# A change to a kernel

A Trainium2 kernel in raw Bass. Each change is traced through the code before it is run; then its result is given, and at the end why.

## The inputs

From the reference program:

~~~python
D_MODEL = 4096
BATCH = 1
SEQ = 256
DEPTH = 1
N_MIXERS = 2
N_ATTN_LAYERS = (DEPTH + N_MIXERS - 1) // N_MIXERS
N_POOL_LAYERS = DEPTH // N_MIXERS
HEAD_DIM = 128
N_HEADS = D_MODEL // HEAD_DIM
N_KV = 8
GROUP = N_HEADS // N_KV
Q_W = N_HEADS * HEAD_DIM
KV_W = N_KV * HEAD_DIM
ATTN_IN_W = 2 * Q_W + 2 * KV_W
WINDOW = 128
BLOCK = 128
ATTN_SCALE = HEAD_DIM ** -0.5
POOL_EXPAND = 2
POOL_W = POOL_EXPAND * D_MODEL
POOL_WINDOWS = (2, 4, 8, 16)
N_POOL_GROUPS = len(POOL_WINDOWS)
POOL_GW = POOL_W // N_POOL_GROUPS
PLE_DIM = 256
EPS = 1e-6
kernel_name = "hybrid_swa_pool_ple_encoder"
_drawn_inputs = setup_inputs
def setup_inputs(seed: int = 0) -> dict:
    key = jax.random.key(seed)
    ks = jax.random.split(key, 16)
    f32 = jnp.float32
    nrm = lambda k, shape, s: jax.random.normal(k, shape, f32) * s
    return {
        "x": nrm(ks[0], (BATCH, SEQ, D_MODEL), 1.0),
        "p": nrm(ks[1], (DEPTH, BATCH, SEQ, PLE_DIM), 1.0),
        "norm_g": 1.0 + nrm(ks[2], (DEPTH, D_MODEL), 0.02),
        "attn_w_in": nrm(ks[3], (N_ATTN_LAYERS, D_MODEL, ATTN_IN_W), D_MODEL ** -0.5),
        "attn_q_norm_g": 1.0 + nrm(ks[4], (N_ATTN_LAYERS, HEAD_DIM), 0.02),
        "attn_k_norm_g": 1.0 + nrm(ks[5], (N_ATTN_LAYERS, HEAD_DIM), 0.02),
        "attn_sink": nrm(ks[6], (N_ATTN_LAYERS, N_HEADS), 0.5),
        "attn_w_out": nrm(ks[7], (N_ATTN_LAYERS, Q_W, D_MODEL), Q_W ** -0.5),
        "pool_w_in": nrm(ks[8], (N_POOL_LAYERS, D_MODEL, 2 * POOL_W), D_MODEL ** -0.5),
        "pool_w_grp": nrm(ks[9], (N_POOL_LAYERS, N_POOL_GROUPS, POOL_GW, POOL_GW), POOL_GW ** -0.5),
        "pool_scale": 1.0 + nrm(ks[10], (N_POOL_LAYERS, POOL_W), 0.1),
        "pool_w_out": nrm(ks[11], (N_POOL_LAYERS, POOL_W, D_MODEL), POOL_W ** -0.5),
        "ple_norm_g": 1.0 + nrm(ks[12], (DEPTH, D_MODEL), 0.02),
        "ple_w_gate": nrm(ks[13], (DEPTH, D_MODEL, D_MODEL), D_MODEL ** -0.5),
        "ple_w_proj": nrm(ks[14], (DEPTH, PLE_DIM, D_MODEL), PLE_DIM ** -0.5),
    }
def setup_inputs(seed=0):
    import zlib
    import numpy as np
    out = dict(_drawn_inputs(seed))
    spreads = {}
    factors = {'norm_g': 8.0,
     'attn_q_norm_g': 8.0,
     'attn_k_norm_g': 8.0,
     'attn_sink': 5.96,
     'ple_norm_g': 64.0,
     'p': 3.717,
     'ple_w_gate': 5.554,
     'ple_w_proj': 3.706}
    for name, (base, spread) in spreads.items():
        noise = np.random.default_rng([zlib.crc32(name.encode()), seed]).standard_normal(out[name].shape)
        drawn = base * np.exp(spread * noise) if base else spread * noise
        out[name] = __import__('jax').numpy.asarray(drawn.astype(out[name].dtype))
    for name, factor in factors.items():
        out[name] = (out[name] * factor).astype(out[name].dtype)
    return out
~~~

## The kernel

This version passes the check below. Parts that the changes do not touch are left out, as marked.

~~~python
import concourse.bass as bass
from concourse import mybir
from contextlib import ExitStack
F32 = mybir.dt.float32
F32R = mybir.dt.float32r
I32 = mybir.dt.int32
ALU = mybir.AluOpType
ACT = mybir.ActivationFunctionType
X_AXIS = mybir.AxisListType.X
P = 128
SEQ = 256
D_MODEL = 4096
TOK = SEQ // P
KT = D_MODEL // P
N = 512
HEAD_DIM = 128
N_KV = 8
GROUP = 4
KV_W = N_KV * HEAD_DIM
Q_W = D_MODEL
PLE = 256
PLE_T = PLE // P
EPS = 1e-6
# ... lines 24 to 26 left out
HALVES = KT // 2
RING = 4
AHEAD = RING
G_K, G_V, G_Q0 = 0, 2, 4
G_Z = lambda c: 5 + 2 * c
G_OUT = G_Z(N_KV - 1) + 1
# ... lines 33 to 41 stand in the diff
        def sb(name, shape, dt=F32):
            return ctx.enter_context(nc.sbuf_tensor(name, shape, dt))
        def sem(name):
            return ctx.enter_context(nc.semaphore(name))
# ... lines 46 to 53 stand in the diff
        w_lo = sb("w_lo", [P, RING, 2 * N], F32R)
        kc_hi, kc_lo = sb("kc_hi", [P, SEQ], F32R), sb("kc_lo", [P, SEQ], F32R)
        vc_hi, vc_lo = sb("vc_hi", [P, TOK, HEAD_DIM], F32R), sb("vc_lo", [P, TOK, HEAD_DIM], F32R)
        qT_hi, qT_lo = sb("qT_hi", [P, TOK, GROUP * P], F32R), sb("qT_lo", [P, TOK, GROUP * P], F32R)
        PT_hi, PT_lo = sb("PT_hi", [P, TOK, GROUP * P], F32R), sb("PT_lo", [P, TOK, GROUP * P], F32R)
        pT_hi = qT_hi[:, 0, :].rearrange("q (j t) -> q j t", j=PLE_T)
        pT_lo = qT_lo[:, 0, :].rearrange("q (j t) -> q j t", j=PLE_T)
        arena = sb("arena", [P, 10240])
        def at(a, size):
            return arena[:, a:a + size]
        kT = at(0, 2048).rearrange("q (h s) -> q h s", h=N_KV)
        v_sb = at(2048, 2048).rearrange("q (t n) -> q t n", t=TOK)
        bias = at(4096, 1536).rearrange("q (h s) -> q h s", h=GROUP)
        S = at(5632, 1024).rearrange("q (h s) -> q h s", h=GROUP)
        squares = at(5632, 1024)
# ... lines 69 to 88 stand in the diff
        mhalf = sb("mhalf", [P, TOK * GROUP])
        half = sb("half", [P, GROUP])
        ssq = sb("ssq", [P, TOK * GROUP])
        rstd = sb("rstd", [P, TOK, GROUP])
        nm = sb("nm", [P, TOK, GROUP])
        sd = sb("sd", [P, TOK, GROUP])
        den = sb("den", [P, TOK, GROUP])
        rinv = sb("rinv", [P, TOK, GROUP])
        bank = [ctx.enter_context(nc.psum_tensor(f"bank{i}", [P, N], F32)) for i in range(8)]
        acc = [bank[0:2], bank[2:4]]
        raw_in = [sem(f"raw_in{i}") for i in range(RING)]
# ... lines 100 to 114 stand in the diff
        kv_hi, kv_lo = sem("kv_hi"), sem("kv_lo")
        scores_ps, scores_sb, rowmax, max_ready = (sem("scores_ps"), sem("scores_sb"), sem("rowmax"),
                                                   sem("max_ready"))
        sink_diff, exp_ready, probs_ready = sem("sink_diff"), sem("exp_ready"), sem("probs_ready")
        probs_tp, probs_hi, probs_lo = sem("probs_tp"), sem("probs_hi"), sem("probs_lo")
        den_sum, rinv_ready, o_ps, o_ready = sem("den_sum"), sem("rinv_ready"), sem("o_ps"), sem("o_ready")
        sg_ready, sz_tp, go_T = sem("sg_ready"), sem("sz_tp"), sem("go_T")
# ... lines 122 to 128 stand in the diff
        @block.sync
        def _(sp):
            def load(h, i, w, col):
                if not (isinstance(h, int) and h < RING):
                    sp.wait_ge(lo_done, h - (RING - 1))
                src = w[2 * P * i:2 * P * (i + 1), bass.ds(col, N)].rearrange("(a q) n -> q a n", q=P)
                dst = raw[:, i % RING, :].rearrange("q (a n) -> q a n", a=2)
                sp.dma_start(dst, src).then_inc(raw_in[i % RING], 16)
            def chunk(g, w, col):
# ... lines 138 to 146 stand in the diff
                load(i, i, w_in, Q_W)
                if i in x_after:
                    load_x(x_after[i])
                if i == 3:
                    load_x(3)
            with sp.Fori(1, G_Q0) as g:
                chunk(g, w_in, g * N + Q_W)
            chunk(G_Q0, w_in, 0)
            with sp.Fori(0, N_KV - 1) as c:
                chunk(c * 2 + G_Z(0), w_in, c * N + (Q_W + 2 * KV_W))
                chunk(c * 2 + (G_Z(0) + 1), w_in, c * N + N)
            chunk(G_Z(N_KV - 1), w_in, Q_W + 2 * KV_W + (N_KV - 1) * N)
            with sp.Fori(0, NOUT) as n:
                chunk(n + G_OUT, w_out, n * N)
            with sp.Fori(0, NOUT) as n:
                chunk(n + G_GATE, w_gate, n * N)
            for n in range(NOUT):
                sp.wait_ge(lo_done, G_PROJ * HALVES + n - (RING - 1))
                src = w_proj[:, n * N:(n + 1) * N].rearrange("(a q) n -> q a n", q=P)
                sp.dma_start(raw[:, n % RING, :].rearrange("q (a n) -> q a n", a=2), src)\
                  .then_inc(raw_in[n % RING], 16)
        @block.gpsimd
        def _(pool):
            pool.memset(ident[:, :], 0.0).then_inc(ident_zero, 1)
# ... lines 171 to 176 stand in the diff
            pool.wait_ge(dist_neg, 1)
            pool.affine_select(out=dist, in_=dist, compare_op=ALU.is_ge, fill=MASKED, base=P + WINDOW,
                               pattern=[[-1, 3 * P]], channel_multiplier=1).then_inc(dist_mask, 1)
            pool.wait_ge(dist_mask, 1)
            pool.affine_select(out=dist, in_=dist, compare_op=ALU.is_ge, fill=MASKED, base=WINDOW - P,
                               pattern=[[1, 3 * P]], channel_multiplier=-1).then_inc(dist_mask, 1)
            pool.wait_ge(dist_mask, 2)
            for h in range(GROUP):
# ... lines 185 to 191 stand in the diff
            for e in range(2):
                pool.wait_ge(qk_mean, e + 1)
                pool.tensor_tensor(rstd_flat, ssq[:, :], mhalf[:, :], ALU.pow).then_inc(qk_rstd, 1)
# ... lines 195 to 197 left out
            with pool.Fori(0, N_KV - 1) as c:
                group(c)
                pool.wait_ge(scores_sb, c * 2 + 2)
                pool.tensor_tensor(bias, bias, half[:, :].unsqueeze(2).to_broadcast([P, GROUP, 3 * P]), ALU.mult)\
                    .then_inc(bias_ready, 1)
            group(N_KV - 1)
            with pool.Fori(0, NOUT) as n:
                pool.wait_ge(acc_free, n + (G_OUT + 1))
# ... lines 206 to 211 stand in the diff
                act.wait_ge(raw_in[i % RING], g * (16 * HALVES // RING) + 16 * (i // RING + 1))
# ... lines 213 to 241 stand in the diff
                nc.scalar.activation(vc_hi[:, :, :], v_sb[:, :, bass.ds(c * HEAD_DIM, HEAD_DIM)], ACT.Copy)\
                  .then_inc(kv_hi, 1)
            def exps(c, b):
                act.wait_ge(max_ready, c * 2 + (b + 1))
                for h in range(GROUP):
                    nc.scalar.activation(S[:, h, :], S[:, h, :], ACT.Exp, bias=nm[:, b, h:h + 1],
                                         accum_out=den[:, b, h:h + 1])
                nc.scalar.activation(sd[:, b, :], sd[:, b, :], ACT.Exp).then_inc(exp_ready, 1)
            def probs_transposed(c, b):
                act.wait_ge(probs_tp, c * 2 + (b + 1))
                for s in range(TOK):
                    last = nc.scalar.activation(PT_hi[:, s, :], bank[4 + s][:, :], ACT.Copy)
                last.then_inc(probs_hi, 1)
            def outputs_transposed(c, b):
                act.wait_ge(o_ps, c * 2 + (b + 1))
                nc.scalar.activation(oT[:, b, :], bank[4][:, :], ACT.Copy).then_inc(o_ready, 1)
            def z_sigmoid(c):
                act.wait_ge(pe_half, (c * 2 + (G_Z(0) + 1)) * HALVES)
                for t in range(TOK):
                    last = nc.scalar.activation(sg[:, t, :], acc[1][t][:, :], ACT.Sigmoid, scale=r[:, t:t + 1])
                last.then_inc(sg_ready, 1)
            def convert_hi(phase, i, g_before, written, count):
                act.wait_ge(pe_half, g_before * HALVES + i + 1)
                act.wait_ge(written, count)
                nc.scalar.activation(aT_hi[:, 2 * i:2 * i + 2, :], nextT[:, 2 * i:2 * i + 2, :], ACT.Copy)\
                  .then_inc(conv_hi, 1)
            def x1_transposed(n):
                act.wait_ge(x1_tp, n + 1)
                for jj in range(4):
                    b = bank[4 + jj // 2][:, (jj % 2) * SEQ:(jj % 2 + 1) * SEQ]
                    last = nc.scalar.activation(nextT[:, bass.ds(n * 4 + jj, 1), :].rearrange("q a t -> q (a t)"), b,
                                                ACT.Copy, scale=g2T[:, bass.ds(n * 4 + jj, 1)])
                last.then_inc(x1_T, 1)
            def x1_squares(n):
                act.wait_ge(acc_free, n + (G_OUT + 1))
                for t in range(TOK):
                    last = nc.scalar.activation(junk[:, t, :], xres[:, t, :], ACT.Square,
                                                accum_out=ss1[:, t, bass.ds(n, 1)])
                last.then_inc(x1_sq, 1)
            def load_residual(n):
                if not (isinstance(n, int) and n == 0):
                    act.wait_ge(x1_sq, n)
                    act.wait_ge(x1_kept, n)
                act.dma_start(xres, x[:, bass.ds(n * N, N)].rearrange("(t q) n -> q t n", q=P)).then_inc(xres_in, 16)
            def gate_sigmoid(n, pair):
                act.wait_ge(pe_half, (n + (G_GATE + 1)) * HALVES)
                for t in range(TOK):
# ... lines 289 to 304 stand in the diff
                        act.wait_ge(acc_free, 4)
                        split_kv(0)
            def attention(c, i):
# ... lines 308 to 333 left out
            for i in range(HALVES):
                hi_half(G_Z(c), i)
                attention(c, i)
                if i >= AHEAD:
                    convert_hi(0, i - AHEAD, G_Z(c), go_T, (i - AHEAD) // 2 + 1)
# ... lines 339 to 345 stand in the diff
                elif i in (8, 9):
                    convert_hi(0, 6 + i, G_Z(c), go_T, N_KV)
                elif i == 10:
# ... lines 349 to 356 stand in the diff
                    if i == 7:
                        x1_transposed(n - 1)
                    elif i == 9:
# ... lines 360 to 363 left out
            with act.Fori(1, NOUT - 1) as n:
                out_chunk(n)
            n = NOUT - 1
            for i in range(HALVES):
# ... lines 368 to 374 left out
                if i >= AHEAD:
                    convert_hi(1, i - AHEAD, G_GATE - 1, x1_T, (i - AHEAD) // 2 + 1)
            for i in range(HALVES):
# ... lines 378 to 380 left out
                elif i == 7:
                    x1_transposed(NOUT - 1)
                elif i in (8, 9):
                    convert_hi(1, 6 + i, G_GATE - 1, x1_T, NOUT)
                elif i == 10:
                    x1_squares(NOUT - 1)
# ... lines 387 to 391 left out
            act.wait_ge(r_ready, 2)
            with act.Fori(0, NOUT // 2 - 1) as m:
                n = m * 2 + 1
                gate_chunk(n, 0)
                gate_chunk(n + 1, 1)
            gate_chunk(NOUT - 1, 0)
            def store(n):
                for t in range(TOK):
                    act.wait_ge(out_ready, TOK * n + t + 1)
                    act.dma_start(out[t * P:(t + 1) * P, n * N:(n + 1) * N], o_out[n % 2][:, t, :])\
                       .then_inc(out_stored[n % 2], 16)
            for n in range(NOUT):
                hi_half(G_PROJ, n)
                if n == 2:
                    gate_sigmoid(NOUT - 1, 1)
                if n >= AHEAD:
                    store(n - AHEAD)
            for n in range(NOUT - AHEAD, NOUT):
                store(n)
            for k in range(2):
                act.wait_ge(out_stored[k], 16 * NOUT)
        @block.vector
        def _(dve):
            def lo_half(g, i):
                dve.wait_ge(hi_done, g * HALVES + (i + 1))
                nc.vector.tensor_tensor(w_lo[:, i % RING, :], raw[:, i % RING, :],
                                        w_hi[:, i % RING, :].bitcast(F32), ALU.subtract).then_inc(lo_done, 1)
            dve.wait_ge(iota_ready, 1)
            nc.vector.tensor_copy(dist, dist_i).then_inc(dist_f, 1)
            dve.wait_ge(dist_f, 1)
# ... lines 422 to 451 stand in the diff
                    last = nc.vector.tensor_scalar(dsts[t], acc[pair][t][:, :], r[:, t:t + 1], None, ALU.mult)
                last.then_inc(acc_free, 1)
            def qk_squares(g):
                dve.wait_ge(acc_free, g + 1)
                flat = qk.rearrange("q t n -> q (t n)")
                nc.vector.tensor_tensor(squares, flat, flat, ALU.mult).then_inc(qk_sq, 1)
            def qk_sums(e, scale=1.0):
                dve.wait_ge(qk_sq, e + 1)
                nc.vector.tensor_reduce(ssq[:, :], squares.rearrange("q (h n) -> q h n", n=HEAD_DIM), X_AXIS,
                                        ALU.add).then_inc(qk_ss, 1)
                dve.wait_ge(qk_ss, e + 1)
                nc.vector.tensor_scalar(ssq[:, :], ssq[:, :], 1.0 / (HEAD_DIM * scale ** 2), EPS / scale ** 2, ALU.mult,
                                        ALU.add)\
                  .then_inc(qk_mean, 1)
            def split_kv(c):
                dve.wait_ge(kv_hi, c + 1)
                nc.vector.tensor_tensor(kc_lo[:, :], kT[:, bass.ds(c, 1), :].rearrange("q a s -> q (a s)"),
# ... lines 469 to 487 stand in the diff
                            qk.rearrange("q t (h n) -> q (t h) n", n=HEAD_DIM),
                            rstd[:, :, :].rearrange("q t h -> q (t h)").unsqueeze(2)
                                .to_broadcast([P, TOK * GROUP, HEAD_DIM]), ALU.mult).then_inc(k_normed, 1)
                    elif i == 8 and g == 4:
                        split_kv(0)
# ... lines 493 to 499 stand in the diff
                dve.wait_ge(scores_ps, c * 2 + (b + 1))
                if b == 0:
# ... lines 502 to 505 left out
                for h in range(GROUP):
                    ps = bank[6 + h // 2][:, (h % 2) * SEQ:(h % 2 + 1) * SEQ]
                    last = nc.vector.scalar_tensor_tensor(S[:, h, :], ps, rstd[:, b, h:h + 1],
                                                          bias[:, h, P * (1 - b):P * (1 - b) + SEQ], ALU.mult, ALU.add)
                last.then_inc(scores_sb, 1)
            def maxima(c, b):
                k = c * 2 + (b + 1)
                dve.wait_ge(scores_sb, k)
                nc.vector.tensor_reduce(nm[:, b, :], S, X_AXIS, ALU.max, negate=True).then_inc(rowmax, 1)
# ... lines 515 to 518 left out
                nc.vector.tensor_tensor(sd[:, b, :], nm[:, b, :], sinks, ALU.subtract).then_inc(max_ready, 1)
            def normalize(c, b):
                k = c * 2 + (b + 1)
                dve.wait_ge(exp_ready, k)
                nc.vector.tensor_tensor(den[:, b, :], den[:, b, :], sd[:, b, :], ALU.add).then_inc(den_sum, 1)
# ... lines 524 to 558 left out
            def gating(c, i):
                if i == 0:
                    probs_lo_part(c, 1)
                elif i == 3:
# ... lines 563 to 566 left out
                    last.then_inc(acc_free, 1)
                elif i == 6:
                    dve.wait_ge(sz_tp, c + 1)
                    dve.wait_ge(o_ready, c * 2 + 2)
                    for jj in range(2):
                        heads = oT.rearrange("q b (h n) -> q h b n", h=GROUP)[:, 2 * jj:2 * jj + 2]
                        last = nc.vector.tensor_tensor(
                            nextT[:, bass.ds(c * 4 + 2 * jj, 2), :].rearrange("q h (b n) -> q h b n", b=TOK),
                            bank[4 + jj][:, :].rearrange("q (h b n) -> q h b n", h=2, b=TOK), heads, ALU.mult)
                    last.then_inc(go_T, 1)
            def convert_lo(k, i):
                dve.wait_ge(conv_hi, k)
                nc.vector.tensor_tensor(aT_lo[:, 2 * i:2 * i + 2, :], nextT[:, 2 * i:2 * i + 2, :],
                                        aT_hi[:, 2 * i:2 * i + 2, :].bitcast(F32), ALU.subtract).then_inc(conv_lo, 1)
# ... lines 581 to 590 left out
            for i in range(HALVES):
                lo_half(G_Z(c), i)
                attention(c, i)
                if i >= AHEAD:
                    convert_lo(i - AHEAD + 1, i - AHEAD)
            for i in range(HALVES):
# ... lines 597 to 599 left out
                    convert_lo(13 + i, 12 + i)
                elif i in (8, 9):
# ... lines 602 to 608 stand in the diff
                dve.wait_ge(xres_in, n * 16 + 16)
                for t in range(TOK):
                    last = nc.vector.tensor_tensor(xres[:, t, :], acc[pair][t][:, :], xres[:, t, :], ALU.add)
                last.then_inc(acc_free, 1)
            with dve.Fori(0, NOUT // 2 - 1) as m:
# ... lines 614 to 619 left out
            for i in range(HALVES):
                lo_half(G_OUT + NOUT - 1, i)
                if i == 2:
                    residual(NOUT - 2, 0)
                if i >= AHEAD:
                    convert_lo(HALVES + i - AHEAD + 1, i - AHEAD)
            for i in range(HALVES):
# ... lines 627 to 629 left out
                if i == 2:
                    residual(NOUT - 1, 1)
# ... lines 632 to 638 stand in the diff
                    convert_lo(HALVES + 7 + i, 6 + i)
# ... lines 640 to 667 stand in the diff
                for jj in range(2):
                    whi = w_hi[:, i % RING, jj * N:(jj + 1) * N]
                    wlo = w_lo[:, i % RING, jj * N:(jj + 1) * N]
                    for t in range(TOK):
                        ahi, alo = hi_of(jj, t), lo_of(jj, t)
                        nc.tensor.matmul(outs[t][:, :], ahi, wlo, start=first and jj == 0, stop=False)
                        nc.tensor.matmul(outs[t][:, :], ahi, whi, start=False, stop=False)
                        last = nc.tensor.matmul(outs[t][:, :], alo, whi, start=False, stop=final and jj == 1)
                last.then_inc(pe_half, 1)
            def half(g, i, pair):
                pe.wait_ge(lo_done, g * HALVES + (i + 1))
                products(acc[pair], lambda jj, t: aT_hi[:, 2 * i + jj, t * P:(t + 1) * P],
                         lambda jj, t: aT_lo[:, 2 * i + jj, t * P:(t + 1) * P], i, i == 0, i == HALVES - 1)
            def transpose_tokens(src, banks, done):
                for t in range(TOK):
                    for h in range(GROUP):
                        last = nc.tensor.transpose(banks[t][:, h * P:(h + 1) * P], src[:, t, h * P:(h + 1) * P],
                                                   ident[:, :])
                last.then_inc(done, 1)
            def transpose_columns(src, banks, done):
                for j in range(4):
                    for t in range(TOK):
# ... lines 690 to 724 stand in the diff
                        transpose_tokens(qk, bank[4:6], qk_tp)
            def scores(c, b):
# ... lines 727 to 731 left out
                for h in range(GROUP):
                    ps = bank[6 + h // 2][:, (h % 2) * SEQ:(h % 2 + 1) * SEQ]
                    qhi, qlo = qT_hi[:, b, h * P:(h + 1) * P], qT_lo[:, b, h * P:(h + 1) * P]
# ... lines 735 to 738 left out
            def transpose_probs(c, b):
# ... lines 740 to 742 left out
                for s in range(TOK):
                    for h in range(GROUP):
                        last = nc.tensor.transpose(bank[4 + s][:, h * P:(h + 1) * P], S[:, h, s * P:(s + 1) * P],
                                                   ident[:, :])
                last.then_inc(probs_tp, 1)
            def head_values(c, b):
                pe.wait_ge(probs_lo, c * 2 + (b + 1))
                for s in range(TOK):
                    nc.tensor.matmul(bank[4][:, :], vc_hi[:, s, :], PT_lo[:, s, :], start=(s == 0), stop=False)
# ... lines 752 to 755 left out
            def attention(c, i):
                if i == 1:
                    pe.wait_ge(acc_free, c * 2 + G_Z(0))
# ... lines 759 to 771 left out
            def gating(c, i):
                if i == 3:
                    pe.wait_ge(acc_free, c * 2 + (G_Z(0) + 1))
                    pe.wait_ge(o_ready, c * 2 + 2)
                    transpose_columns(sg, bank[4:6], sz_tp)
            with pe.Fori(0, N_KV - 1) as c:
                g = c * 2 + G_Z(0)
                pe.wait_ge(acc_free, g - 1)
# ... lines 780 to 782 left out
                pe.wait_ge(acc_free, g)
# ... lines 784 to 787 left out
            pe.wait_ge(acc_free, G_Z(c) - 1)
# ... lines 789 to 791 left out
            pe.wait_ge(acc_free, G_OUT - 1)
            for i in range(HALVES):
# ... lines 794 to 806 stand in the diff
            with pe.Fori(0, NOUT // 2 - 1) as m:
                n = m * 2 + 1
                for k in range(2):
                    pe.wait_ge(acc_free, n + (G_OUT + k - 1))
# ... lines 811 to 814 left out
            pe.wait_ge(acc_free, G_GATE - 2)
            for i in range(HALVES):
                half(G_GATE - 1, i, 1)
                if i == 4:
                    x1_transpose(NOUT - 2)
            pe.wait_ge(acc_free, G_GATE - 1)
            for i in range(HALVES):
                pe.wait_ge(conv_lo, HALVES + i + 1)
                half(G_GATE, i, 0)
                if i == 4:
                    x1_transpose(NOUT - 1)
            with pe.Fori(0, NOUT // 2 - 1) as m:
                n = m * 2 + 1
                for k in range(2):
                    pe.wait_ge(acc_free, n + (G_GATE + k - 1))
                    for i in range(HALVES):
                        half(n + (G_GATE + k), i, (1 + k) % 2)
            pe.wait_ge(acc_free, G_PROJ - 2)
            for i in range(HALVES):
                half(G_PROJ - 1, i, 1)
            pe.wait_ge(pT_split, 1)
            for n in range(NOUT):
                pe.wait_ge(lo_done, G_PROJ * HALVES + n + 1)
                if n < 2:
# ... lines 839 to 861 stand in the diff
~~~

## The check

Each version is built for the chip and then run in the instruction-level simulator with its race detector on. The run must end, and the outputs must be finite and agree with the reference within bounds. A version can fail by a data race, a semaphore race, a deadlock, NaN or inf, wrong values, a read of memory that it has not written, or a refusal by the build. The simulator fills memory that was never written with NaN and refuses most reads of bytes that still belong to an earlier tile.

## Change 1, to the kernel above

~~~diff
--- before.py
+++ after.py
@@ -33,9 +33,9 @@
 G_GATE = G_OUT + D_MODEL // N
 G_PROJ = G_GATE + D_MODEL // N
 NOUT = D_MODEL // N
-def encoder_layer(nc, x, p, norm_g, w_in, q_g, k_g, sink, w_out, ple_g, w_gate, w_proj, out):
+SQUARE_STEPS = (6, 8, 9, 11, 12, 14, 15)
+def encoder_layer(nc, x, xT, pT, norm_gT, w_in, q_gT, k_gT, sink, w_out, ple_gT, w_gate, w_proj, out):
     x = x[0]
-    p = p[0, 0]
     w_in, w_out, w_gate, w_proj, out = w_in[0], w_out[0], w_gate[0], w_proj[0], out[0]
     ctx = ExitStack()
     with ctx:
@@ -46,8 +46,7 @@
         aT_hi = sb("aT_hi", [P, KT, SEQ], F32R)
         aT_lo = sb("aT_lo", [P, KT, SEQ], F32R)
         stage = sb("stage", [P, KT * SEQ])
-        x_in = stage[:, :].rearrange("q (t n) -> q t n", t=TOK)
-        gates = x_in
+        gates = stage[:, :].rearrange("q (t n) -> q t n", t=TOK)
         nextT = stage[:, :].rearrange("q (j t) -> q j t", t=SEQ)
         raw = sb("raw", [P, RING, 2 * N])
         w_hi = sb("w_hi", [P, RING, 2 * N], F32R)
@@ -69,20 +68,20 @@
         qk = at(6656, 1024).rearrange("q (t n) -> q t n", t=TOK)
         sg = qk
         oT = at(7680, 1024).rearrange("q (b n) -> q b n", b=TOK)
-        vecs = at(8704, P)
+        xT_sq = [at(2048 * k, 2048).rearrange("q (j t) -> q j t", t=SEQ) for k in range(2)]
+        sq_sum = at(5632, 1024).rearrange("q (j t) -> q j t", t=SEQ)
         dist_i = at(8832, 384).bitcast(I32)
         dist = at(9216, 384)
         x1 = at(0, 8192).rearrange("q (t n) -> q t n", t=TOK)
         xres = at(8192, 1024).rearrange("q (t n) -> q t n", t=TOK)
-        p_in = at(9216, TOK * PLE).rearrange("q (t n) -> q t n", t=TOK)
+        p_in = at(9216, PLE_T * SEQ).rearrange("q (j t) -> q j t", j=PLE_T)
         junk = at(9216, 1024).rearrange("q (t n) -> q t n", t=TOK)
         o_out = [at(8192 + 1024 * k, 1024).rearrange("q (t n) -> q t n", t=TOK) for k in range(2)]
         ident = sb("ident", [P, P])
-        NV = 2 * KT + 2
-        vecT = sb("vecT", [P, NV])
-        g1T, g2T, qgT, kgT = vecT[:, 0:KT], vecT[:, KT:2 * KT], vecT[:, 2 * KT:2 * KT + 1], vecT[:, 2 * KT + 1:NV]
+        g1T, g2T = sb("g1T", [P, KT]), sb("g2T", [P, KT])
+        qgT, kgT = sb("qgT", [P, 1]), sb("kgT", [P, 1])
+        ones = sb("ones", [P, 1])
         nsink = sb("nsink", [P, N_KV * GROUP])
-        ss0 = sb("ss0", [P, TOK, 4])
         ss1 = sb("ss1", [P, TOK, NOUT])
         ssr = sb("ssr", [P, TOK])
         r = sb("r", [P, TOK])
@@ -100,15 +99,15 @@
         hi_done, lo_done = sem("hi_done"), sem("lo_done")
         pe_half = sem("pe_half")
         acc_free = sem("acc_free")
-        x_landed = [sem(f"x_landed{i}") for i in range(8)]
+        x_landed = [sem(f"x_landed{i}") for i in range(KT // 4)]
         vec_landed, sink_landed = sem("vec_landed"), sem("sink_landed")
         ident_zero, ident_ready = sem("ident_zero"), sem("ident_ready")
         iota_ready, dist_f, dist_neg = sem("iota_ready"), sem("dist_f"), sem("dist_neg")
         dist_mask, bias_ready = sem("dist_mask"), sem("bias_ready")
         exponent_ready = sem("exponent_ready")
-        vec_tp, vec_ready, nsink_ready = sem("vec_tp"), sem("vec_ready"), sem("nsink_ready")
-        xT_ps, xT_hi, xT_lo = sem("xT_ps"), sem("xT_hi"), sem("xT_lo")
-        ss0_part, ss_sum, mean_ready, r_ready = sem("ss0_part"), sem("ss_sum"), sem("mean_ready"), sem("r_ready")
+        nsink_ready = sem("nsink_ready")
+        xT_hi, xT_lo = sem("xT_hi"), sem("xT_lo")
+        sq_ready, sq_added, sq_total, ss_sum, mean_ready, r_ready = sem("sq_ready"), sem("sq_added"), sem("sq_total"), sem("ss_sum"), sem("mean_ready"), sem("r_ready")
         qk_sb, qk_sq, qk_ss, qk_mean, qk_rstd = (sem("qk_sb"), sem("qk_sq"), sem("qk_ss"), sem("qk_mean"),
                                                  sem("qk_rstd"))
         k_normed, qk_tp, qk_T, qT_split = sem("k_normed"), sem("qk_tp"), sem("qk_T"), sem("qT_split")
@@ -122,7 +121,8 @@
         conv_hi, conv_lo = sem("conv_hi"), sem("conv_lo")
         xres_in, x1_kept, x1_tp, x1_T, x1_sq = (sem("xres_in"), sem("x1_kept"), sem("x1_tp"), sem("x1_T"),
                                                 sem("x1_sq"))
-        p_landed, p_tp, pT_top, pT_split = sem("p_landed"), sem("p_tp"), sem("pT_top"), sem("pT_split")
+        p_landed, pT_top, pT_split = sem("p_landed"), sem("pT_top"), sem("pT_split")
+        proj_0 = sem("proj_0")
         gated_proj, out_ready = sem("gated_proj"), sem("out_ready")
         out_stored = [sem(f"out_stored{k}") for k in range(2)]
         block = ctx.enter_context(nc.Block())
@@ -138,9 +138,8 @@
                 for i in range(HALVES):
                     load(g * HALVES + i, i, w, col)
             def load_x(k):
-                cols = slice(k * N, (k + 1) * N)
-                sp.dma_start(x_in[:, :, cols], x[:, cols].rearrange("(t q) n -> q t n", q=P))\
-                  .then_inc(x_landed[k], 16)
+                src = xT[4 * P * k:4 * P * (k + 1), :].rearrange("(j q) t -> q j t", q=P)
+                sp.dma_start(nextT[:, 4 * k:4 * k + 4, :], src).then_inc(x_landed[k], 16)
             x_after = {1: 1, 3: 2, 5: 4, 7: 5, 9: 6, 11: 7}
             load_x(0)
             for i in range(HALVES):
@@ -171,6 +170,7 @@
             pool.wait_ge(ident_zero, 1)
             pool.affine_select(out=ident[:, :], in_=ident[:, :], compare_op=ALU.not_equal, fill=1.0, base=0,
                                pattern=[[-1, P]], channel_multiplier=1).then_inc(ident_ready, 1)
+            pool.memset(ones[:, :], 1.0).then_inc(exponent_ready, 1)
             pool.memset(half[:, :], 0.5).then_inc(exponent_ready, 1)
             pool.memset(mhalf[:, :], -0.5).then_inc(exponent_ready, 1)
             pool.iota(dist_i, pattern=[[-1, 3 * P]], base=P, channel_multiplier=1).then_inc(iota_ready, 1)
@@ -185,7 +185,7 @@
                 last = pool.tensor_scalar(bias[:, h, :], dist, 2.0 ** (-8.0 * (h + 1) / (N_KV * GROUP)), None,
                                           ALU.mult)
             last.then_inc(bias_ready, 1)
-            pool.wait_ge(exponent_ready, 2)
+            pool.wait_ge(exponent_ready, 3)
             rstd_flat = rstd[:, :, :].rearrange("q t h -> q (t h)")
             pool.wait_ge(mean_ready, 1)
             pool.tensor_tensor(r[:, :], ssr[:, :], mhalf[:, 0:TOK], ALU.pow).then_inc(r_ready, 1)
@@ -206,6 +206,10 @@
                 pool.tensor_copy(x1[:, :, bass.ds(n * N, N)], xres).then_inc(x1_kept, 1)
             pool.wait_ge(mean_ready, 2)
             pool.tensor_tensor(r[:, :], ssr[:, :], mhalf[:, 0:TOK], ALU.pow).then_inc(r_ready, 1)
+            for n in range(NOUT - 1):
+                pool.wait_ge(gated_proj, TOK * (n + 1))
+                pool.tensor_tensor(o_out[n % 2], o_out[n % 2], x1[:, :, n * N:(n + 1) * N], ALU.add)\
+                    .then_inc(out_ready, TOK)
         @block.scalar
         def _(act):
             def hi_half(g, i):
@@ -213,29 +217,31 @@
                 if not (isinstance(g, int) and g == 0 and i < RING):
                     act.wait_ge(pe_half, g * HALVES + (i - RING + 1))
                 nc.scalar.activation(w_hi[:, i % RING, :], raw[:, i % RING, :], ACT.Copy).then_inc(hi_done, 1)
-            for row, src in ((0, norm_g), (KT, ple_g)):
-                act.dma_start(vecs[row:row + KT, :], src[0, :].rearrange("(j q) -> j q", q=P)).then_inc(vec_landed, 16)
-            for row, src in ((2 * KT, q_g), (2 * KT + 1, k_g)):
-                act.dma_start(vecs[row:row + 1, :], src[0:1, :]).then_inc(vec_landed, 16)
+            for dst, src in ((g1T, norm_gT), (g2T, ple_gT), (qgT, q_gT), (kgT, k_gT)):
+                act.dma_start(dst[:, :], src).then_inc(vec_landed, 16)
             act.dma_start(nsink[:, :], sink[0, :].partition_broadcast(P)).then_inc(sink_landed, 16)
             def xT_hi_pair(i):
-                act.wait_ge(xT_ps, i + 1)
+                act.wait_ge(x_landed[i // 2], 16)
                 for jj in range(2):
                     j = 2 * i + jj
-                    last = nc.scalar.activation(aT_hi[:, j, :], bank[4 + i % 4][:, jj * SEQ:(jj + 1) * SEQ],
-                                                ACT.Copy, scale=g1T[:, j:j + 1])
+                    last = nc.scalar.activation(aT_hi[:, j, :], nextT[:, j, :], ACT.Copy, scale=g1T[:, j:j + 1])
                 last.then_inc(xT_hi, 1)
+            def x_squares(m):
+                act.wait_ge(x_landed[2 * m + 1], 16)
+                if m >= 2:
+                    act.wait_ge(sq_added, 2 * (m - 1) - 1)
+                nc.scalar.activation(xT_sq[m % 2], nextT[:, 8 * m:8 * m + 8, :], ACT.Square).then_inc(sq_ready, 1)
             def k_transposed(e):
                 act.wait_ge(qk_tp, e + 1)
                 for t in range(TOK):
                     last = nc.scalar.activation(kT[:, 4 * e:4 * e + 4, t * P:(t + 1) * P],
                                                 bank[4 + t][:, :].rearrange("q (h n) -> q h n", h=GROUP),
-                                                ACT.Copy, scale=kgT)
+                                                ACT.Copy, scale=kgT[:, :])
                 last.then_inc(qk_T, 1)
             def q_transposed(c):
                 act.wait_ge(qk_tp, c + 3)
                 for t in range(TOK):
-                    last = nc.scalar.activation(qT_hi[:, t, :], bank[4 + t][:, :], ACT.Copy, scale=qgT)
+                    last = nc.scalar.activation(qT_hi[:, t, :], bank[4 + t][:, :], ACT.Copy, scale=qgT[:, :])
                 last.then_inc(qk_T, 1)
             def split_kv(c):
                 nc.scalar.activation(kc_hi[:, :], kT[:, bass.ds(c, 1), :].rearrange("q a s -> q (a s)"), ACT.Copy)
@@ -289,16 +295,16 @@
                     last = nc.scalar.activation(gates[:, t, bass.ds(n * N, N)], acc[pair][t][:, :], ACT.Sigmoid,
                                                 scale=r[:, t:t + 1])
                 last.then_inc(acc_free, 1)
-            act.wait_ge(vec_tp, 1)
-            nc.scalar.activation(vecT[:, :], bank[7][:, 0:NV], ACT.Copy).then_inc(vec_ready, 1)
-            act.wait_ge(vec_ready, 1)
+            act.wait_ge(vec_landed, 64)
             for i in range(HALVES):
                 xT_hi_pair(i)
                 hi_half(0, i)
+                if i in (4, 7, 10, 13):
+                    x_squares((i - 4) // 3)
             for g in (1, 2, 3, 4):
                 for i in range(HALVES):
                     hi_half(g, i)
-                    if i == 7 and g <= 2:
+                    if i == 8 and g <= 2:
                         k_transposed(g - 1)
                     elif i == 7 and g == 4:
                         act.wait_ge(qk_T, 2)
@@ -339,7 +345,7 @@
             for i in range(HALVES):
                 hi_half(G_OUT, i)
                 if i == 0:
-                    act.dma_start(p_in, p.rearrange("(t q) n -> q t n", q=P)).then_inc(p_landed, 16)
+                    act.dma_start(p_in, pT.rearrange("(j q) t -> q j t", q=P)).then_inc(p_landed, 16)
                 gating(c, i)
                 if i < 2:
                     convert_hi(0, 12 + i, G_Z(c), go_T, (12 + i) // 2 + 1)
@@ -349,8 +355,8 @@
                     act.wait_ge(go_T, N_KV)
                     load_residual(0)
                 elif i == 11:
-                    act.wait_ge(p_tp, 1)
-                    nc.scalar.activation(qT_hi[:, 0, :], bank[6][:, :], ACT.Copy).then_inc(pT_top, 1)
+                    act.wait_ge(p_landed, 16)
+                    nc.scalar.activation(pT_hi, p_in, ACT.Copy).then_inc(pT_top, 1)
             def out_chunk(n):
                 for i in range(HALVES):
                     hi_half(n + G_OUT, i)
@@ -422,30 +428,26 @@
             nc.vector.scalar_tensor_tensor(dist, dist, -1.0, dist, ALU.mult, ALU.min).then_inc(dist_neg, 1)
             dve.wait_ge(sink_landed, 16)
             nc.vector.tensor_scalar(nsink[:, :], nsink[:, :], -1.0, None, ALU.mult).then_inc(nsink_ready, 1)
-            dve.wait_ge(vec_ready, 1)
+            dve.wait_ge(vec_landed, 64)
+            def add_squares(k):
+                m = (k + 1) // 2
+                dve.wait_ge(sq_ready, m + 1)
+                if k == 0:
+                    a, b = xT_sq[0][:, 0:4, :], xT_sq[0][:, 4:8, :]
+                else:
+                    dve.wait_ge(sq_added, k)
+                    a, b = sq_sum, xT_sq[m % 2][:, 4 * (1 - k % 2):4 * (1 - k % 2) + 4, :]
+                nc.vector.tensor_tensor(sq_sum, a, b, ALU.add).then_inc(sq_added, 1)
             for i in range(HALVES):
                 dve.wait_ge(xT_hi, i + 1)
                 for jj in range(2):
                     j = 2 * i + jj
-                    last = nc.vector.scalar_tensor_tensor(aT_lo[:, j, :], bank[4 + i % 4][:, jj * SEQ:(jj + 1) * SEQ],
-                                                          g1T[:, j:j + 1], aT_hi[:, j, :].bitcast(F32), ALU.mult,
-                                                          ALU.subtract)
+                    last = nc.vector.scalar_tensor_tensor(aT_lo[:, j, :], nextT[:, j, :], g1T[:, j:j + 1],
+                                                          aT_hi[:, j, :].bitcast(F32), ALU.mult, ALU.subtract)
                 last.then_inc(xT_lo, 1)
                 lo_half(0, i)
-                if i % 2 == 1:
-                    t, k = (i // 2) % 2, i // 4
-                    dve.wait_ge(x_landed[2 * k], 16)
-                    dve.wait_ge(x_landed[2 * k + 1], 16)
-                    if i > 1:
-                        dve.wait_ge(ss0_part, i // 2)
-                    xs = x_in[:, t, k * 1024:(k + 1) * 1024]
-                    nc.vector.scalar_tensor_tensor(squares, xs, 1.0, xs, ALU.mult, ALU.mult,
-                                                   accum_out=ss0[:, t, k:k + 1]).then_inc(ss0_part, 1)
-            dve.wait_ge(ss0_part, 8)
-            nc.vector.tensor_reduce(ssr[:, :], ss0[:, :, :], X_AXIS, ALU.add).then_inc(ss_sum, 1)
-            dve.wait_ge(ss_sum, 1)
-            nc.vector.tensor_scalar(ssr[:, :], ssr[:, :], 1.0 / D_MODEL, EPS, ALU.mult, ALU.add)\
-              .then_inc(mean_ready, 1)
+                if i in SQUARE_STEPS:
+                    add_squares(SQUARE_STEPS.index(i))
             def evacuate(g, pair, dsts):
                 dve.wait_ge(pe_half, g * HALVES + HALVES)
                 for t in range(TOK):
@@ -469,19 +471,24 @@
                                         kc_hi[:, :].bitcast(F32), ALU.subtract)
                 nc.vector.tensor_tensor(vc_lo[:, :, :], v_sb[:, :, bass.ds(c * HEAD_DIM, HEAD_DIM)],
                                         vc_hi[:, :, :].bitcast(F32), ALU.subtract).then_inc(kv_lo, 1)
-            dve.wait_ge(r_ready, 1)
             for g in (1, 2, 3, 4):
                 for i in range(HALVES):
                     lo_half(g, i)
                     e = g - 1
-                    if i == 2 and g <= 2:
+                    if i == 1 and g == 1:
+                        dve.wait_ge(sq_total, 1)
+                        nc.vector.tensor_scalar(ssr[:, :], bank[6][:, 0:TOK], 1.0 / D_MODEL, EPS, ALU.mult, ALU.add)\
+                          .then_inc(mean_ready, 1)
+                    elif i == 3 and g == 1:
+                        dve.wait_ge(r_ready, 1)
+                    if i == 3 and g <= 2:
                         evacuate(e, e % 2, [qk[:, t, :] for t in range(TOK)])
-                    elif i == 2:
+                    elif i == 3:
                         evacuate(e, e % 2, [v_sb[:, t, (e - 2) * N:(e - 1) * N] for t in range(TOK)])
-                    elif i == 3 and g <= 2:
+                    elif i == 4 and g <= 2:
                         qk_squares(e)
                         qk_sums(e)
-                    elif i == 5 and g <= 2:
+                    elif i == 6 and g <= 2:
                         dve.wait_ge(qk_rstd, e + 1)
                         nc.vector.tensor_tensor(
                             qk.rearrange("q t (h n) -> q (t h) n", n=HEAD_DIM),
@@ -493,7 +500,7 @@
             def q_lo(c):
                 dve.wait_ge(qk_T, c + 3)
                 for t in range(TOK):
-                    last = nc.vector.scalar_tensor_tensor(qT_lo[:, t, :], bank[4 + t][:, :], qgT,
+                    last = nc.vector.scalar_tensor_tensor(qT_lo[:, t, :], bank[4 + t][:, :], qgT[:, :],
                                                           qT_hi[:, t, :].bitcast(F32), ALU.mult, ALU.subtract)
                 last.then_inc(qT_split, 1)
             def score_rows(c, b):
@@ -602,7 +609,7 @@
                     convert_lo(7 + i, 6 + i)
                 elif i == 12:
                     dve.wait_ge(pT_top, 1)
-                    nc.vector.tensor_tensor(qT_lo[:, 0, :], bank[6][:, :], qT_hi[:, 0, :].bitcast(F32), ALU.subtract)\
+                    nc.vector.tensor_tensor(pT_lo, p_in, pT_hi.bitcast(F32), ALU.subtract)\
                       .then_inc(pT_split, 1)
             def residual(n, pair):
                 dve.wait_ge(pe_half, (n + (G_OUT + 1)) * HALVES)
@@ -632,7 +639,7 @@
                 elif i == 12:
                     dve.wait_ge(x1_sq, NOUT)
                     nc.vector.tensor_reduce(ssr[:, :], ss1[:, :, :], X_AXIS, ALU.add).then_inc(ss_sum, 1)
-                    dve.wait_ge(ss_sum, 2)
+                    dve.wait_ge(ss_sum, 1)
                     nc.vector.tensor_scalar(ssr[:, :], ssr[:, :], 1.0 / D_MODEL, EPS, ALU.mult, ALU.add)\
                       .then_inc(mean_ready, 1)
                 if i in (8, 9):
@@ -640,28 +647,35 @@
             with dve.Fori(1, NOUT) as n:
                 for i in range(HALVES):
                     lo_half(n + G_GATE, i)
-            def output(n):
-                cols = slice(n * N, (n + 1) * N)
+            def gate_projection(n):
                 dve.wait_ge(pe_half, G_PROJ * HALVES + n + 1)
-                if n == NOUT - 1:
-                    dve.wait_ge(acc_free, G_PROJ)
                 if n >= 2:
                     dve.wait_ge(out_stored[n % 2], 16 * TOK * (n // 2))
                 for t in range(TOK):
-                    nc.vector.tensor_tensor(o_out[n % 2][:, t, :], acc[n % 2][t][:, :], gates[:, t, cols], ALU.mult)\
-                      .then_inc(gated_proj, 1)
-                for t in range(TOK):
+                    nc.vector.tensor_tensor(o_out[n % 2][:, t, :], acc[n % 2][t][:, :],
+                                            gates[:, t, n * N:(n + 1) * N], ALU.mult).then_inc(gated_proj, 1)
+            def last_output(n):
+                dve.wait_ge(acc_free, G_PROJ)
+                dve.wait_ge(out_stored[n % 2], 16 * TOK * (n // 2))
+                for t in range(TOK):
+                    if t == 0:
+                        dve.wait_ge(proj_0, 1)
+                    else:
+                        dve.wait_ge(pe_half, G_PROJ * HALVES + n + 1)
+                    nc.vector.tensor_tensor(o_out[n % 2][:, t, :], acc[n % 2][t][:, :],
+                                            gates[:, t, n * N:(n + 1) * N], ALU.mult).then_inc(gated_proj, 1)
                     dve.wait_ge(gated_proj, TOK * n + t + 1)
-                    nc.vector.tensor_tensor(o_out[n % 2][:, t, :], o_out[n % 2][:, t, :], x1[:, t, cols], ALU.add)\
-                      .then_inc(out_ready, 1)
-            dve.wait_ge(x1_kept, NOUT)
+                    nc.vector.tensor_tensor(o_out[n % 2][:, t, :], o_out[n % 2][:, t, :], x1[:, t, n * N:(n + 1) * N],
+                                            ALU.add).then_inc(out_ready, 1)
             dve.wait_ge(acc_free, G_PROJ - 1)
             for n in range(NOUT):
                 lo_half(G_PROJ, n)
                 if n >= AHEAD - 1:
-                    output(n - (AHEAD - 1))
-            for n in range(NOUT - (AHEAD - 1), NOUT):
-                output(n)
+                    gate_projection(n - (AHEAD - 1))
+            for n in range(NOUT - (AHEAD - 1), NOUT - 1):
+                gate_projection(n)
+            dve.wait_ge(x1_kept, NOUT)
+            last_output(NOUT - 1)
         @block.tensor
         def _(pe):
             def products(outs, hi_of, lo_of, i, first, final):
@@ -690,35 +704,22 @@
                         last = nc.tensor.transpose(banks[j // 2][:, (j % 2) * SEQ + t * P:(j % 2) * SEQ + (t + 1) * P],
                                                    src[:, t, j * P:(j + 1) * P], ident[:, :])
                 last.then_inc(done, 1)
-            def x_pair(i):
-                if i % 2 == 0:
-                    pe.wait_ge(x_landed[i // 2], 16)
-                if i == 3:
-                    pe.wait_ge(vec_ready, 1)
-                if i >= 4:
-                    pe.wait_ge(xT_lo, i - 3)
-                for jj in range(2):
-                    j = 2 * i + jj
-                    for t in range(TOK):
-                        last = nc.tensor.transpose(bank[4 + i % 4][:, jj * SEQ + t * P:jj * SEQ + (t + 1) * P],
-                                                   x_in[:, t, j * P:(j + 1) * P], ident[:, :])
-                last.then_inc(xT_ps, 1)
-            pe.wait_ge(ident_ready, 1)
-            pe.wait_ge(vec_landed, 64)
-            nc.tensor.transpose(bank[7][:, 0:NV], vecs[0:NV, :], ident[0:NV, 0:NV]).then_inc(vec_tp, 1)
-            for i in range(4):
-                x_pair(i)
             for i in range(HALVES):
                 pe.wait_ge(xT_lo, i + 1)
                 half(0, i, 0)
-                if i + 4 < HALVES:
-                    x_pair(i + 4)
+            pe.wait_ge(exponent_ready, 1)
+            pe.wait_ge(sq_added, 7)
+            for t in range(TOK):
+                for j in range(4):
+                    last = nc.tensor.matmul(bank[6][:, t:t + 1], sq_sum[:, j, t * P:(t + 1) * P], ones[:, :],
+                                            start=(j == 0), stop=(j == 3))
+            last.then_inc(sq_total, 1)
             for g in (1, 2, 3, 4):
                 if g >= 2:
                     pe.wait_ge(acc_free, g - 1)
                 for i in range(HALVES):
                     half(g, i, g % 2)
-                    if i == 4 and g <= 2:
+                    if i == 5 and g <= 2:
                         pe.wait_ge(k_normed, g)
                         if g == 2:
                             pe.wait_ge(qk_T, 1)
@@ -794,13 +795,6 @@
                 pe.wait_ge(conv_lo, i + 1)
                 half(G_OUT, i, 0)
                 gating(c, i)
-                if i == 8:
-                    pe.wait_ge(p_landed, 16)
-                    for j in range(PLE_T):
-                        for t in range(TOK):
-                            last = nc.tensor.transpose(bank[6][:, j * SEQ + t * P:j * SEQ + (t + 1) * P],
-                                                       p_in[:, t, j * P:(j + 1) * P], ident[:, :])
-                    last.then_inc(p_tp, 1)
             def x1_transpose(n):
                 pe.wait_ge(acc_free, n + (G_OUT + 1))
                 transpose_columns(xres, bank[4:6], x1_tp)
@@ -839,23 +833,48 @@
                     pe.wait_ge(acc_free, G_PROJ - 1 + n)
                 else:
                     pe.wait_ge(gated_proj, TOK * (n - 1))
+                if n == NOUT - 1:
+                    for t in range(TOK):
+                        for jj in range(PLE_T):
+                            whi = w_hi[:, n % RING, jj * N:(jj + 1) * N]
+                            wlo = w_lo[:, n % RING, jj * N:(jj + 1) * N]
+                            phi, plo = pT_hi[:, jj, t * P:(t + 1) * P], pT_lo[:, jj, t * P:(t + 1) * P]
+                            nc.tensor.matmul(acc[n % 2][t][:, :], phi, wlo, start=(jj == 0), stop=False)
+                            nc.tensor.matmul(acc[n % 2][t][:, :], phi, whi, start=False, stop=False)
+                            last = nc.tensor.matmul(acc[n % 2][t][:, :], plo, whi, start=False, stop=(jj == PLE_T - 1))
+                        last.then_inc(pe_half if t else proj_0, 1)
+                    break
                 products(acc[n % 2], lambda jj, t: pT_hi[:, jj, t * P:(t + 1) * P],
                          lambda jj, t: pT_lo[:, jj, t * P:(t + 1) * P], n, True, True)
-_INS = ["x", "p", "norm_g", "attn_w_in", "attn_q_norm_g", "attn_k_norm_g", "attn_sink", "attn_w_out", "ple_norm_g",
-        "ple_w_gate", "ple_w_proj"]
 def kernel(**inputs):
     import numpy as _np
     import concourse.bacc as _bacc
     from concourse import mybir as _mybir
     from concourse.bass_utils import run_bass_kernel_spmd as _run
+    given = {name: _np.asarray(inputs[name]) for name in (
+        "x", "p", "norm_g", "attn_w_in", "attn_q_norm_g", "attn_k_norm_g", "attn_sink", "attn_w_out", "ple_norm_g",
+        "ple_w_gate", "ple_w_proj")}
+    laid_out = {
+        "x": given["x"],
+        "xT": given["x"][0].T,
+        "pT": given["p"][0, 0].T,
+        "norm_gT": given["norm_g"][0].reshape(KT, P).T,
+        "w_in": given["attn_w_in"],
+        "q_gT": given["attn_q_norm_g"].T,
+        "k_gT": given["attn_k_norm_g"].T,
+        "sink": given["attn_sink"],
+        "w_out": given["attn_w_out"],
+        "ple_gT": given["ple_norm_g"][0].reshape(KT, P).T,
+        "w_gate": given["ple_w_gate"],
+        "w_proj": given["ple_w_proj"],
+    }
     nc = _bacc.Bacc("TRN2", target_bir_lowering=False, num_devices=1)
-    arrays, args = {}, []
-    for name in _INS:
-        a = _np.ascontiguousarray(inputs[name])
+    arrays, args = {}, {}
+    for name, a in laid_out.items():
+        a = _np.ascontiguousarray(a)
         arrays[f"in_{name}_dram"] = a
-        args.append(nc.dram_tensor(f"in_{name}_dram", a.shape, _mybir.dt.from_np(a.dtype), kind="ExternalInput").ap())
+        args[name] = nc.dram_tensor(f"in_{name}_dram", a.shape, _mybir.dt.from_np(a.dtype), kind="ExternalInput").ap()
     result = nc.dram_tensor("out_dram", (1, SEQ, D_MODEL), _mybir.dt.float32, kind="ExternalOutput").ap()
-    x, p, norm_g, w_in, q_g, k_g, sink, w_out, ple_g, w_gate, w_proj = args
-    encoder_layer(nc, x, p, norm_g, w_in, q_g, k_g, sink, w_out, ple_g, w_gate, w_proj, result)
+    encoder_layer(nc, **args, out=result)
     r = _run(nc, [arrays], core_ids=[0])
     return r.results[0]["out_dram"]
~~~

### Trace

1. The diff, in order.
 - Signature: `xT`, `pT`, transposed gains. `x_in` goes, and `nextT` takes the x load.
 - Arena: `xT_sq` at 0 and 2048, `sq_sum` at 5632, `p_in` as [q,j,t] at 9216. New `ones`; separate `g1T`, `g2T`, `qgT`, `kgT`.
 - Semaphores: `sq_ready`, `sq_added`, `sq_total`, `proj_0` come; `vec_tp`, `vec_ready`, `xT_ps`, `p_tp`, `ss0_part` go.
 - Pool: `ones` memset, `exponent_ready` to 3, output adds for n = 0..6 with `then_inc(out_ready, TOK)`.
 - ACT: hi split straight from `nextT`, `x_squares`, `k_transposed` at i = 8, `pT_hi` from `p_in`.
 - DVE: `add_squares`, mean from `bank[6]`, later k steps, `ss_sum` 1, `gate_projection`, `last_output`.
 - PE: input transposes removed, ones-matmul into `bank[6]`, split last projection. Host: layouts.

2. Layouts. `xT` is [4096,256]; "(j q) t -> q j t" puts feature 128j+q on partition q. `norm_g[0].reshape(32,128).T` gives [128,32] with the same q, j. `pT` is [256,256], and `p_in[q,j,t]` matches `w_proj` under "(a q) n". The keyword names match the signature. `load_x` covers k = 0..7 once each. The four gain loads sum to 64, and both ACT and DVE wait for 64. No mismatch.

3. Does `x_squares(m)` read tiles that have not landed? It waits `x_landed[2m+1]` and reads j = 8m..8m+7, loads 2m and 2m+1. At i = 4, 7, 10, 13, `xT_hi_pair(i)` has already waited loads up to i//2 = 2, 3, 5, 6. The even loads 0, 2, 4, 6 are covered.

4. Ring of two `xT_sq`. k=0 reads both halves of m=0; k=1,2 read m=1 slices 0:4, 4:8; k=3,4 read m=2; k=5,6 read m=3. `x_squares(2)` waits `sq_added` 1, `x_squares(3)` waits 3, which is after k=2. DVE at i = 6, 8, 9, 11, 12, 14, 15 needs `sq_ready` 1,2,2,3,3,4,4, made at ACT i = 4,7,7,10,10,13,13. Each producer comes earlier and there is no cycle. Each in-place add waits `sq_added` k.

5. Sum of squares. PE waits `exponent_ready` 1 (`ones` is the first increment) and `sq_added` 7, then writes `bank[6]` columns 0 and 1, tokens on partitions. The second `start` clears written bits, not data (the Trainium skill's PSUM page), and column 0's group is finished. DVE waits `sq_total` at g=1, i=1. `squares` shares 5632 with `sq_sum`, but `qk_squares` runs at i=4, after that wait. `kT` and `v_sb` overwrite `xT_sq` only after chains that follow the last add.

6. The PE wait on `ident_ready` is gone. Who orders `ident`? Its first use follows `exponent_ready` 1, from a Pool memset issued after the `affine_select`. Each Q7 core goes through its shares in order and completion needs all eight cores, so `ident` is complete too. `k_normed` adds a later Pool dependence.

7. k steps moved. DVE g=1: i=3 waits `r_ready`, then evacuates; i=4 sums; i=6 scales. PE after half(1,5) waits `k_normed` 1, which needs lo_half(1,6), hence hi_half(1,6), which needs `pe_half` 19; PE has given 22. ACT at i=8 needs `pe_half` 21. At g=4, i=3, `acc_free` reaches 4 before ACT's i=7 step needs it. No deadlock. `ss_sum` now has one increment, so its wait of 1 is right.

8. `pT_hi` lies over `qT_hi`. ACT at i=11 of G_OUT has passed hi_half waits on `pe_half` in that chunk, so PE's last scores are over. DVE's `pT_lo` follows `pT_top`. `junk` overwrites `p_in` after `acc_free` G_OUT+1, issued by DVE behind its own read of `p_in`.

9. `dve.wait_ge(x1_kept, NOUT)` moved behind seven gate projections. `o_out[0]` is the `xres` bytes, which Pool's copy 7 reads. DVE first waits `acc_free` G_PROJ-1, given by ACT after `r_ready` 2, which Pool increments behind copy 7. That closes the overwrite. Pool's own reads of `x1` come behind `gated_proj`, which hangs on the same chain.

10. Split last projection. PE at n=7 waits `gated_proj` 12, so projection 5 has left acc[1]. `proj_0` covers bank 2, and `pe_half` G_PROJ*16+8 covers bank 3. DVE reads each only after its own signal, while PE writes the other bank.

11. Output counts. Pool adds 0..6 raise `out_ready` to 2, 4, ..., 14. ACT `store(n)` waits 2n+1 and 2n+2. For n=0..5 these are met only by Pool: after add 5 the count is 12. `gate_projection(2)` waits `out_stored[0]` 32, one store pair, and n=6 waits 96, three pairs. The reuse is safe.

12. The last trip has two incrementers. Pool add 6 waits `gated_proj` 14 and adds 2. DVE `last_output(7)` adds 1 twice. Does anything put DVE's increment behind Pool's? DVE waits:
 - `acc_free` G_PROJ: ACT's sigmoid.
 - `out_stored[1]` 96: stores 1, 3, 5, needing `out_ready` only to 12.
 - `proj_0`: PE, which needed `gated_proj` 12 and `lo_done`.
 - `gated_proj` 15: DVE's own.
 - `x1_kept` 8: Pool's much earlier copies.

 None needs Pool add 6. With add 6 slow, `out_ready` goes 12 to 13 by DVE's t=0 add, and 14 by t=1. ACT's `store(6)` waits of 13 and 14 are then met by tile 7's increments, and the DMA would read `o_out[0]` while Pool updates it.

13. Does timing hide it? Store 5 costs about 2 µs of DMA, then DVE does a multiply and an add. Pool add 6 on [128,1024] takes a little over 2 µs by the Trainium skill's GPSIMD rate. The usual run likely has Pool first, with correct numbers. No semaphore fixes that order, and a detector working on ordering sees 13 reachable by increments of two engines. Before the change, DVE alone incremented `out_ready`.

14. Weighing. Squares, ident, `xres` and the PSUM steps close on waits. The remaining fault is `out_ready`, shared by Pool add 6 and DVE's last output without an order between them. Its semaphore form precedes the data race on `o_out[0]`. The forecast is a semaphore race. The doubt is whether the detector flags unordered increments when the run's own order was benign.

Verdict before the run: it fails with a semaphore race (chance of passing: 27 in 100).

### Result

The version failed with a semaphore race.

~~~text
SemaphoreRace: Activation (I-2332) waits for semaphore $175 out_ready >= 13, which can be met by Pool (I-932) (incremented it to 14) and also by DVE (I-3427) (incremented it to 15): on hardware the wait may pass after either.
~~~

## Trying a fix

Step 12 found this fault: Pool's add 6 (I-932) takes `out_ready` to 14, unordered against DVE's increments in `last_output` (I-3427, to 15), so ACT's wait for 13 is ambiguous. DVE must wait for Pool's 14 before its first add; its earlier multiply stays free.

~~~diff
--- before.py
+++ after.py
@@ -666,4 +666,6 @@
                                             gates[:, t, n * N:(n + 1) * N], ALU.mult).then_inc(gated_proj, 1)
                     dve.wait_ge(gated_proj, TOK * n + t + 1)
+                    if t == 0:
+                        dve.wait_ge(out_ready, TOK * n)
                     nc.vector.tensor_tensor(o_out[n % 2][:, t, :], o_out[n % 2][:, t, :], x1[:, t, n * N:(n + 1) * N],
                                             ALU.add).then_inc(out_ready, 1)
~~~

Pool's seven adds alone make 14, so both DVE increments now follow every increment that the waits up to 14 count. No cycle arises: add 6 needs only `gated_proj` 14, which DVE gives before `last_output`. Waits for 15 and 16 remain DVE's. The risk is a fault hidden behind the first message, such as the removed `ident_ready` wait or the moved `x1_kept` wait; the traced chains make that less likely. Chance of passing: 88 in 100.

The patched version passed the check.

The run confirms that ordering DVE's increments behind Pool's add 6 satisfies the check; the patched version was not run on a chip. The patch cures the fault. It holds DVE's first add and, behind that, the t = 1 multiply until add 6 is complete. "DVE must wait" is too strong: a second semaphore for the last output, awaited in `store(7)`, would leave DVE free of that wait.

## Why change 1 failed

The rule comes from the message: a wait must not be one that either of two engines' increments can meet without the other's, where nothing orders them. An increment that the wait does not count is harmless once it is ordered after the wait, or after the increments that the wait counts. Before the change DVE alone raised `out_ready`, so its own program order sufficed.

A chip could be harmed: with add 6 late, DVE's two increments would meet both waits of `store(6)`, and the DMA would read `o_out[0]` before or during Pool's add.

The trace in hindsight. Step 12 decided it: it listed DVE's waits before its last increments and found none behind Pool's add 6. Step 11's counts are right: `gate_projection(6)` waits 16 * 2 * 3 = 96, three store pairs. Its statement "For n=0..5 these are met only by Pool" holds because DVE's `last_output` waits for store 5, which step 12 supplies. The result settles step 14's doubt: the checker objects although Pool incremented first in that run. Step 13's timing was an estimate; the message's 14 before 15 agrees with its order. The patched version's pass bears out that the missing order was the fault.

To carry over. When a change moves part of a semaphore's increments to another engine, check for each wait value whether the other engine's increments could reach it first, and look for an order that puts the increments it does not count behind the wait itself or behind those it counts.
